# A change to a kernel

A Trainium2 kernel in Tile for eight cores. Each change is traced through the code before it is run; then its result is given, and at the end why.

## The inputs

From the reference program:

~~~python
D_MODEL = 1024
BATCH = 1
SEQ = 128
DEPTH = 1
DEC_BATCH = 1
DEC_SEQ = 1024
PAST_LEN = 128
GRID_W = 64
CHUNK = 128
D_G = 1024
G_HEADS = 8
G_DIM = D_G // G_HEADS
D_RNN = 1024
LRU_HEADS = 16
LRU_DIM = D_RNN // LRU_HEADS
CONV_W = 4
CONV_PAD_L = 2
LRU_C = 8.0
D_FF = 4 * D_MODEL
N_MOD = 6
EPS = 1e-6
SPLITS = [D_G, 2 * D_G, 2 * D_G + D_RNN, 2 * D_G + 2 * D_RNN, 2 * D_G + 2 * D_RNN + D_MODEL]
IN_COLS = 2 * D_G + 2 * D_RNN + 2 * D_MODEL
kernel_name = "hybrid_gmlp_rglru_diffusion_step"
_drawn_inputs = setup_float32
def setup_float32(seed: int = 0) -> dict:
    key = jax.random.key(0)
    ks = jax.random.split(key, 32)
    nrm = lambda k, s, sc: jax.random.normal(k, s, jnp.float32) * sc
    p_lam = jax.random.uniform(ks[20], (DEPTH, 2, D_RNN), jnp.float32, 0.9, 0.999)
    return {
        'x_prompt': nrm(ks[0], (BATCH, SEQ, D_MODEL), 1.0),
        'x_sample': nrm(ks[1], (DEC_BATCH, DEC_SEQ, D_MODEL), 1.0),
        'state_lru': nrm(ks[2], (DEC_BATCH, DEPTH, 2, D_RNN), 0.5),
        'c': nrm(ks[3], (DEC_BATCH, D_MODEL), 1.0),
        'c_ctx': nrm(ks[4], (D_MODEL,), 1.0),
        'w_ada': nrm(ks[5], (DEPTH, D_MODEL, N_MOD * D_MODEL), 0.5 * D_MODEL ** -0.5),
        'b_ada': nrm(ks[6], (DEPTH, N_MOD * D_MODEL), 0.01),
        'g_pre_mix': 1.0 + nrm(ks[7], (DEPTH, D_MODEL), 0.05),
        'g_post_mix': 1.0 + nrm(ks[8], (DEPTH, D_MODEL), 0.05),
        'g_pre_mlp': 1.0 + nrm(ks[9], (DEPTH, D_MODEL), 0.05),
        'g_post_mlp': 1.0 + nrm(ks[10], (DEPTH, D_MODEL), 0.05),
        'w_in': nrm(ks[11], (DEPTH, D_MODEL, IN_COLS), D_MODEL ** -0.5),
        'g_sgu': 1.0 + nrm(ks[12], (DEPTH, D_G), 0.05),
        'w_sp': nrm(ks[13], (DEPTH, G_HEADS, CHUNK, CHUNK), CHUNK ** -0.5),
        'b_sp': 1.0 + nrm(ks[14], (DEPTH, G_HEADS, CHUNK), 0.05),
        'conv_w': nrm(ks[15], (DEPTH, CONV_W, D_RNN), CONV_W ** -0.5),
        'conv_b': nrm(ks[16], (DEPTH, D_RNN), 0.01),
        'w_ra': nrm(ks[17], (DEPTH, 2, LRU_HEADS, LRU_DIM, LRU_DIM), LRU_DIM ** -0.5),
        'b_ra': nrm(ks[18], (DEPTH, 2, D_RNN), 0.1),
        'w_ri': nrm(ks[19], (DEPTH, 2, LRU_HEADS, LRU_DIM, LRU_DIM), LRU_DIM ** -0.5),
        'b_ri': nrm(ks[21], (DEPTH, 2, D_RNN), 0.1),
        'lam': jnp.log(p_lam) - jnp.log1p(-p_lam),
        'w_br_g': nrm(ks[22], (DEPTH, D_G, D_MODEL), D_G ** -0.5),
        'w_br_r': nrm(ks[23], (DEPTH, D_RNN, D_MODEL), D_RNN ** -0.5),
        'w_out': nrm(ks[24], (DEPTH, D_MODEL, D_MODEL), D_MODEL ** -0.5),
        'w_ff1': nrm(ks[25], (DEPTH, D_MODEL, D_FF), D_MODEL ** -0.5),
        'w_ff2': nrm(ks[26], (DEPTH, D_FF, D_MODEL), D_FF ** -0.5),
    }
def setup_float32(seed=0):
    import zlib
    import numpy as np
    out = dict(_drawn_inputs(seed))
    spreads = {}
    factors = {'state_lru': 7.429,
     'g_post_mix': 4.33,
     'g_pre_mlp': 3.628,
     'g_post_mlp': 4.108,
     'g_sgu': 7.947,
     'b_sp': 8.0,
     'b_ra': 2.868}
    for name, (base, spread) in spreads.items():
        noise = np.random.default_rng([zlib.crc32(name.encode()), seed]).standard_normal(out[name].shape)
        drawn = base * np.exp(spread * noise) if base else spread * noise
        out[name] = __import__('jax').numpy.asarray(drawn.astype(out[name].dtype))
    for name, factor in factors.items():
        out[name] = (out[name] * factor).astype(out[name].dtype)
    return out
def setup_inputs():
    return {k: jnp.asarray(v).astype(jnp.bfloat16) for k, v in setup_float32(0).items()}
~~~

## The kernel

This version passes the check below.

~~~python
from contextlib import ExitStack
from concourse import mybir, bass
from concourse.libnrt import PhysicalAddress, get_dma_mask_from_physical, logical_to_physical_core_id
from concourse.masks import make_identity
BF = mybir.dt.bfloat16
F32 = mybir.dt.float32
AF = mybir.ActivationFunctionType
OP = mybir.AluOpType
ET = mybir.EngineType
AX = ("core_a", "core_b", "hbm")
EPS = 1e-6
def input_shard_spec():
    return {
        "x_prompt": (None, AX, None),
        "x_sample": (None, AX, None),
        "c": (None, AX),
        "c_ctx": (AX,),
        "w_ada": (None, AX, None),
        "state_lru": (None, None, None, AX),
        "g_sgu": (None, AX),
        "w_sp": (None, AX, None, None),
        "b_sp": (None, AX, None),
        "conv_w": (None, None, AX),
        "conv_b": (None, AX),
        "w_ra": (None, None, AX, None, None),
        "b_ra": (None, None, AX),
        "w_ri": (None, None, AX, None, None),
        "b_ri": (None, None, AX),
        "lam": (None, None, AX),
        "w_ff1": (None, None, "hbm"),
        "w_ff2": (None, "hbm", None),
    }
def kernel(tc, ins, outs):
    nc = tc.nc
    P = 128
    NO = 144
    NH = (64, 80)
    HL = ((0, 64), (64, 144))
    FL = ((0, 96), (96, 144))
    SYNC = mybir.DependencyInfo(mybir.DependencyClass.Sync, mybir.DependencyReason.DATA)
    xp, xsamp = ins["x_prompt"][0], ins["x_sample"][0]
    out_p, out_s, out_st = outs[0][0], outs[1][0], outs[2][0, 0]
    with ExitStack() as es:
        cst = es.enter_context(tc.sbuf_pool(name="cst", bufs=1))
        big = es.enter_context(tc.sbuf_pool(name="big", bufs=1))
        ps = es.enter_context(tc.psum_pool(name="ps", bufs=1))
        def zbank(dt=F32, name="zb"):
            return ps.tile([P, 512 if dt == F32 else 1024], dt, name=name, tag="z", bufs=6)
        def sbank(shape, dt=F32, name="sbk"):
            return ps.tile(shape, dt, name=name, tag="s", bufs=2)
        xh = big.tile([P, 4, 8, 2 * NO], BF, name="xh", tag="xt")
        ss_all = cst.tile([P, 8, 9], F32, name="ss_all")
        ag_all = cst.tile([P, 8, 2, NO], BF, name="ag_all")
        yg_all = cst.tile([P, 8, NO], BF, name="yg_all")
        yr_all = cst.tile([P, 8, NO], BF, name="yr_all")
        h2p = [cst.tile([P, 8, n], BF, name=f"h2p{i}") for i, n in enumerate(NH)]
        fr = [cst.tile([P, 8, hi - lo], BF, name=f"fr{i}") for i, (lo, hi) in enumerate(FL)]
        st_all = cst.tile([2, 8, P], BF, name="st_all")
        tok_all = cst.tile([P, 8, 1], F32, name="tok_all")
        wbr2 = [big.tile([P, 8, 1024], BF, name=f"wb{i}") for i in range(2)]
        wbg, wbr = wbr2
        mod1_all = wbr[:, :, 0:64].bitcast(F32)
        mod2_all = wbr[:, :, 64:192].bitcast(F32)
        cc = es.enter_context(tc.collective(
            replica_groups=[list(range(8))], sems=19,
            shared_outs=[t[:] for t in (xh, ss_all, ag_all, yg_all, yr_all, *h2p, *fr, st_all, tok_all,
                                        *wbr2)]))
        sems = list(cc.sems)
        es.enter_context(tc.manual_schedule(engines={ET.PE, ET.Activation, ET.DVE, ET.Pool, ET.SP}))
        def allgather(dst, src, sem, pat="R p f -> S p R f"):
            inc = cc.remote_dma_broadcast_einops(dst[:], src[:], remote_sem=sem, repeat=pat)
            cc.wait_inc(sem, inc, acquire=[dst[:]])
        def alltoall(dst, src, sem, pat="R p S f -> S p R f"):
            inc = cc.remote_dma_broadcast_einops(dst[:], src[:], remote_sem=sem, rearrange=pat)
            cc.wait_inc(sem, inc, acquire=[dst[:]])
        def arms():
            for arm in tc.SwitchCoreId([ET.Pool], n=128):
                me = arm.logical % 8
                def target(r):
                    pd = logical_to_physical_core_id(arm.logical - me + r, arm.node_id_4 & 1, trn_type="TRN2")
                    pa = PhysicalAddress.from_phys(pd)
                    return dict(pid=pa.pnc, routing_id=pa.rid, dma_engine_mask=get_dma_mask_from_physical(arm.pa.phys, pd))
                yield me, target
        def to_partner(dst, src, sem):
            for me, target in arms():
                cc.remote_dma(dst[:], src, remote_sem=sem, **target(me ^ 1))
            cc.wait_inc(sem, 16, acquire=[dst[:]])
        chain = []
        def bigload(out, in_, depth=3, after=None):
            d = nc.sync.dma_start(out=out, in_=in_)
            if len(chain) >= depth:
                tc.add_manual_dep(d.ins, chain[-depth].ins.name, SYNC, reason="load depth")
            if after is not None:
                tc.add_manual_dep(d.ins, after.ins.name, SYNC, reason="leave the queues to the exchange")
            chain.append(d)
        U, V, XR, GR, GA, GB = range(6)
        rvb = cst.tile([56, P], BF, name="rvb")
        rv2 = cst.tile([13, P], BF, name="rv2")
        rv3 = cst.tile([24, P], BF, name="rv3", tag="rvb")
        cT = cst.tile([P, 2], BF, name="cT")
        wada = ins["w_ada"][0]
        ada1 = [big.tile([P, 1024], BF, name=f"ada1{m}", tag=f"w{6 + m}") for m in range(2)]
        xo_row = big.tile([P, 1024], BF, name="xo_row", tag="th2")
        xo_pr = big.tile([P, P], BF, name="xo_pr", tag="th3")
        with nc.allow_non_contiguous_dma("one value per partition"):
            nc.scalar.dma_start(out=cT[:, 0:1], in_=ins["c"].rearrange("o p -> p o"))
            nc.sync.dma_start(out=xo_row[:], in_=xsamp)
            nc.sync.dma_start(out=cT[:, 1:2], in_=ins["c_ctx"].rearrange("(p o) -> p o", o=1))
        nc.scalar.dma_start(out=xo_pr[:], in_=xp.rearrange("r (k p) -> (r k) p", p=P))
        nc.sync.dma_start(out=ada1[0][:], in_=wada[:, 0:1024])
        wsrc = ins["w_in"][0].rearrange("(k p) n -> p k n", p=P)
        win = [big.tile([P, 8, P], BF, name=f"win{m}", tag=f"w{m}") for m in range(6)]
        def load_w(m, after=None):
            bigload(win[m][:], wsrc[:, :, bass.ds(pid * 128 + m * 1024, 128)], after=after)
        nc.sync.dma_start(out=ada1[1][:], in_=wada[:, 1024:2048])
        pid = nc.sync.partition_id()
        load_w(XR)
        nc.sync.dma_start(out=rvb[0:48, :], in_=ins["b_ada"][0].rearrange("(k p) -> k p", p=P))
        nc.sync.dma_start(out=rvb[48:56, :], in_=ins["g_pre_mix"][0].rearrange("(k p) -> k p", p=P))
        nc.sync.dma_start(out=rv2[0:4, :], in_=ins["conv_w"][0])
        nc.sync.dma_start(out=rv2[4:5, :], in_=ins["conv_b"][:, :])
        nc.sync.dma_start(out=rv2[5:7, :], in_=ins["b_ra"][0])
        nc.sync.dma_start(out=rv2[7:9, :], in_=ins["b_ri"][0])
        ada2 = big.tile([P, 4096], BF, name="ada2", tag="ada2")
        def load_br(t, nm):
            src = ins[nm][0].rearrange("(k p) n -> p k n", p=P)
            for h in range(4):
                bigload(t[:, 2 * h:2 * h + 2], src[:, 2 * h:2 * h + 2])
        def late_loads(after):
            load_w(V, after)
            load_w(GA)
            load_w(U)
            for h in range(2):
                bigload(ada2[:, 2048 * h:2048 * h + 2048], wada[:, 2048 + 2048 * h:4096 + 2048 * h])
            load_w(GB)
            load_w(GR)
            for j, nm in enumerate(("g_post_mix", "g_pre_mlp", "g_post_mlp")):
                nc.sync.dma_start(out=rv3[8 * j:8 * j + 8, :], in_=ins[nm][0].rearrange("(k p) -> k p", p=P))
            load_br(wbg, "w_br_g")
        ident = cst.tile([P, P], BF, name="ident")
        make_identity(nc, ident[:])
        ones = cst.tile([P, P], BF, name="ones")
        nc.vector.memset(ones[:], 1.0)
        mhalf = cst.tile([P, 16], F32, name="mhalf")
        nc.vector.memset(mhalf[:], -0.5)
        epst = cst.tile([P, 1], F32, name="epst")
        nc.vector.memset(epst[:], EPS)
        quart = cst.tile([P, 1], F32, name="quart")
        nc.vector.memset(quart[:], 0.25)
        wblk = cst.tile([P, 4, P], BF, name="wblk")
        nc.vector.memset(wblk[:], 0.0)
        rowt = cst.tile([P, 256], BF, name="rowt")
        nc.vector.memset(rowt[:], 0.0)
        xrb = big.tile([P, 1158], BF, name="xrb", tag="xrb")
        nc.vector.memset(xrb[:, 0:2], 0.0)
        nc.vector.memset(xrb[:, 1026:1029], 0.0)
        nc.vector.memset(xrb[:, 1157:1158], 0.0)
        blk = big.tile([P, P], F32, name="blk", tag="L3")
        nc.gpsimd.memset(blk[:], 1.0)
        for sg, base in ((1, 0), (-1, 7)):
            nc.gpsimd.affine_select(out=blk[:], in_=blk[:], compare_op=OP.is_ge, fill=0.0, base=base,
                                    pattern=[[-8 * sg, 16], [0, 8]], channel_multiplier=sg)
        for gi, nm in enumerate(("w_ra", "w_ri")):
            for h in range(2):
                nc.gpsimd.dma_start(out=wblk[64 * h:64 * h + 64, 2 * gi:2 * gi + 2, 64 * h:64 * h + 64],
                                    in_=ins[nm][0, :, h].rearrange("d i j -> i d j"))
        nc.gpsimd.dma_start(out=rv2[9:11, :], in_=ins["state_lru"][0, 0])
        nc.gpsimd.dma_start(out=rv2[11:13, :], in_=ins["lam"][0])
        warm = cst.tile([P, 1], F32, name="warm")
        thc = cst.tile([P, 2], F32, name="thc")
        nc.scalar.activation(warm[:], epst[:], AF.Tanh)
        nc.scalar.activation(thc[:], cT[:], AF.Tanh, scale=0.5)
        nc.scalar.activation(warm[:], epst[:], AF.Sqrt)
        tch = cst.tile([P, 2], F32, name="tch")
        scT = cst.tile([P, 2], BF, name="scT")
        ssx = cst.tile([P, 2], F32, name="ssx")
        sxp = cst.tile([P, 1], F32, name="sxp")
        junk = big.tile([P, 1024], BF, name="junk", tag="L5")
        xhr = big.tile([P, 1024], BF, name="xhr", tag="L0")
        xhp = big.tile([P, P], BF, name="xhp", tag="L1")
        nc.vector.scalar_tensor_tensor(junk[:], xo_row[:], 1.0, xo_row[:], OP.mult, OP.mult, accum_out=ssx[:, 0:1])
        nc.vector.scalar_tensor_tensor(junk[:, 0:128], xo_pr[:], 1.0, xo_pr[:], OP.mult, OP.mult, accum_out=sxp[:])
        nc.vector.scalar_tensor_tensor(tch[:], thc[:], 1.0, cT[:], OP.add, OP.mult)
        nc.vector.tensor_scalar(scT[:], tch[:], 0.5, None, OP.mult)
        sps_ = sbank([P, 1], name="sps_")
        nc.tensor.matmul(sps_[:], lhsT=blk[:], rhs=sxp[:], start=True, stop=True)
        rsx = cst.tile([P, 2], F32, name="rsx")
        nc.scalar.activation(rsx[:, 0:1], ssx[:, 0:1], AF.Sqrt, scale=1.0 / 1024, bias=epst[:])
        nc.scalar.activation(rsx[:, 1:2], sps_[:], AF.Sqrt, scale=1.0 / 1024, bias=epst[:])
        nc.vector.reciprocal(rsx[:, 0:1], rsx[:, 0:1])
        nc.vector.tensor_scalar(xhr[:, 0:256], xo_row[:, 0:256], rsx[:, 0:1], None, OP.mult)
        nc.scalar.activation(xhr[:, 512:1024], xo_row[:, 512:1024], AF.Copy, scale=rsx[:, 0:1])
        nc.vector.reciprocal(rsx[:, 1:2], rsx[:, 1:2])
        nc.vector.tensor_scalar(xhp[:], xo_pr[:], rsx[:, 1:2], None, OP.mult)
        v1 = cst.tile([P, 56], F32, name="v1")
        cs = cst.tile([P, 2], F32, name="cs")
        ncs = cst.tile([P, 2], F32, name="ncs")
        def modpart(w, n, dst):
            for t in range(n):
                nc.tensor.matmul(dst[:, 2 * t:2 * t + 2], lhsT=w(t), rhs=scT[:], start=True, stop=True, skip_group_check=True)
        pm1 = sbank([P, 32], name="pm1")
        modpart(lambda t: ada1[t // 8][:, 128 * (t % 8):128 * (t % 8) + 128], 16, pm1)
        m1p = cst.tile([P, 32], F32, name="m1p", tag="mp")
        nc.vector.tensor_copy(m1p[:], pm1[:])
        allgather(mod1_all, m1p, sems[0])
        nc.vector.tensor_scalar(xhr[:, 256:512], xo_row[:, 256:512], rsx[:, 0:1], None, OP.mult)
        wps = sbank([P, P], name="wps")
        def keep_warm(n):
            for _ in range(n):
                nc.tensor.matmul(wps[:], lhsT=ident[:], rhs=ones[:], start=True, stop=True)
        xhs = big.tile([P, 4, 2 * NO], BF, name="xhs", tag="L2")
        xhs_v = xhs[:].rearrange("p j (k t) -> p (j k) t", t=NO)
        xo = big.tile([P, 8, NO], BF, name="xo")
        def rows_T(rows, pr, dst, after):
            tpp = sbank([P, P], BF, "tpp")
            nc.tensor.transpose(tpp[:], pr[:], ident[:])
            nc.vector.tensor_copy(dst[:, :, 128:144], tpp[:].rearrange("p (r k) -> p k r", k=8))
            for b in range(2):
                tp = zbank(BF)
                for kk in range(4):
                    nc.tensor.transpose(tp[:, 128 * kk:128 * kk + 128], rows[:, 512 * b + 128 * kk:512 * b + 128 * kk + 128], ident[:])
                for h in range(2):
                    j = 2 * b + h
                    d = (nc.scalar.copy if b else nc.vector.tensor_copy)(
                        dst[:, 2 * j:2 * j + 2, 0:128], tp[:, 256 * h:256 * h + 256].rearrange("p (k t) -> p k t", t=128))
                    after(j, d)
        def send_piece(j, d):
            allgather(xh[:, j], xhs[:, j], sems[(1, 15, 17, 18)[j]])
            if j == 3:
                late_loads(d)
        rows_T(xhr, xhp, xhs_v, send_piece)
        wsp = cst.tile([P, P], BF, name="wsp", tag="wsp")
        nc.gpsimd.dma_start(out=wsp[:], in_=ins["w_sp"][0, 0])
        nc.gpsimd.dma_start(out=rowt[0:1, 0:128], in_=ins["b_sp"][0])
        nc.gpsimd.dma_start(out=rowt[0:1, 128:256], in_=ins["g_sgu"][:, :])
        tpb = sbank([P, 56], BF, "tpb")
        nc.tensor.transpose(tpb[:], rvb[:], ident[0:56, 0:56])
        nc.vector.tensor_copy(v1[:], tpb[:])
        rows_T(xo_row, xo_pr, xo, lambda j, d: None)
        tpv2 = sbank([P, 13], BF, "tpv2")
        keep_warm(12)
        nc.tensor.transpose(tpv2[:], rv2[:], ident[0:13, 0:13])
        v2 = cst.tile([P, 35], F32, name="v2")
        lamt = cst.tile([P, 2], F32, name="lamt")
        convw, convb = v2[:, 24:28], v2[:, 28:29]
        hS = big.tile([P, 8, 1152], BF, name="hS", tag="hS")
        A1 = cst.tile([P, 8, 2], F32, name="A1")
        m1 = cst.tile([P, 16, 2], F32, name="m1", tag="ms")
        def modsum(dst, src, o):
            nc.vector.tensor_reduce(dst.rearrange("p n c -> p (n c)"), src.rearrange("p r n -> p n r"), mybir.AxisListType.X, OP.add)
            nc.vector.tensor_tensor(dst, dst, v1[:, o:o + dst.shape[1]].unsqueeze(2).broadcast_to(list(dst.shape)), OP.add)
        modsum(m1[:], mod1_all, 0)
        nc.vector.scalar_tensor_tensor(A1[:], m1[:, 8:16], 1.0, v1[:, 48:56].unsqueeze(2).broadcast_to([P, 8, 2]), OP.add, OP.mult)
        def modulate(j):
            src = [xh[:, j, :, NO * kk:NO * kk + NO] for kk in range(2)]
            for kk in range(2):
                k = 2 * j + kk
                nc.vector.tensor_scalar(hS[:, k, 0:1024].rearrange("p (r t) -> p r t", t=128), src[kk][:, :, 0:128],
                                        A1[:, k, 0:1], m1[:, k, 0:1], OP.mult, OP.add)
            for kk in range(2):
                k = 2 * j + kk
                dst = hS[:, k, 1024:1152].rearrange("p (r t) -> p r t", t=16)
                if j == 3:
                    nc.scalar.activation(dst, src[kk][:, :, 128:144], AF.Identity, scale=A1[:, k, 1:2], bias=m1[:, k, 1:2])
                else:
                    nc.vector.tensor_scalar(dst, src[kk][:, :, 128:144], A1[:, k, 1:2], m1[:, k, 1:2], OP.mult, OP.add)
        PIECES = ((0, 512), (512, 1024), (1024, 1152))
        def zpiece(m, lo, hi):
            zp = zbank()
            for k in range(8):
                nc.tensor.matmul(zp[:, 0:hi - lo], lhsT=win[m][:, k, :], rhs=hS[:, k, lo:hi], start=(k == 0), stop=(k == 7))
            return zp
        W = 1155
        xr_ps = {}
        def xr_mm(j):
            for i, (lo, hi) in enumerate(PIECES):
                if j == 0:
                    xr_ps[i] = zbank()
                for k in (2 * j, 2 * j + 1):
                    nc.tensor.matmul(xr_ps[i][:, 0:hi - lo], lhsT=win[XR][:, k, :], rhs=hS[:, k, lo:hi], start=(k == 0), stop=(k == 7))
        def xr_ev(j):
            lo, hi = PIECES[j]
            off = 2 + lo if lo < 1024 else 1029
            (nc.vector.tensor_copy if j == 1 else nc.scalar.copy)(xrb[:, off:off + hi - lo], xr_ps[j][:, 0:hi - lo])
        gv = big.tile([P, 9, P], BF, name="gv", tag="gv")
        gsq = big.tile([P, 9, P], BF, name="gsq", tag="gsq")
        ssv = cst.tile([P, 9], F32, name="ssv")
        v_ps = {}
        def v_mm(c):
            c0 = c // 4 * 4
            if c == c0:
                v_ps[c0] = zbank()
            for k in range(8):
                nc.tensor.matmul(v_ps[c0][:, 128 * (c - c0):128 * (c - c0) + 128], lhsT=hS[:, k, 128 * c:128 * c + 128],
                                 rhs=win[V][:, k, :], start=(k == 0), stop=(k == 7))
        def v_ev(c0, c1):
            nc.scalar.activation(gv[:, c0:c1], v_ps[c0][:, 0:128 * (c1 - c0)].rearrange("p (c f) -> p c f", f=P), AF.Gelu_apprx_tanh)
        dg = cst.tile([P, 4, P], BF, name="dg")
        hb = cst.tile([P, 4], F32, name="hb")
        sp = cst.tile([P, 8], F32, name="sp")
        def small_consts():
            nc.vector.tensor_copy(v2[:, 24:35], tpv2[:, 0:11])
            nc.vector.tensor_copy(lamt[:], tpv2[:, 11:13])
            lam = lamt[:]
            nc.vector.tensor_scalar(sp[:, 0:2], lam, -1.0, None, OP.mult)
            nc.vector.tensor_tensor(sp[:, 2:4], lam, sp[:, 0:2], OP.min)
            nc.scalar.activation(sp[:, 4:6], sp[:, 2:4], AF.Exp)
            nc.scalar.activation(sp[:, 6:8], sp[:, 4:6], AF.Ln, bias=1.0)
            nc.scalar.activation(warm[:], epst[:], AF.Gelu_apprx_tanh)
            for k in range(4):
                nc.vector.tensor_scalar(dg[:, k], ident[:], convw[:, k:k + 1], None, OP.mult)
            nc.vector.tensor_scalar(hb[:], v2[:, 29:33], 0.5, None, OP.mult)
        def decay_consts():
            nc.vector.scalar_tensor_tensor(cs[:], sp[:, 0:2], 0.0, sp[:, 6:8], OP.max, OP.add)
            nc.vector.tensor_scalar(ncs[:], cs[:], -4.0, None, OP.mult)
            nc.vector.tensor_scalar(cs[:], cs[:], -8.0, None, OP.mult)
        for j in range(4):
            modulate(j)
            xr_mm(j)
            if j == 0:
                small_consts()
            if j == 3:
                decay_consts()
                for i in range(3):
                    xr_ev(i)
        xc = big.tile([P, W], BF, name="xc", tag="xc")
        GP = ((0, 512), (512, 1024), (1024, W))
        def conv(j):
            lo, hi = GP[j]
            zp = zbank()
            for k in range(4):
                nc.tensor.matmul(zp[:, 0:hi - lo], lhsT=dg[:, k], rhs=xrb[:, lo + k:hi + k], start=(k == 0), stop=(k == 3))
            if j == 1:
                nc.scalar.activation(xc[:, lo:hi], zp[:, 0:hi - lo], AF.Identity, bias=convb)
            else:
                nc.vector.tensor_scalar(xc[:, lo:hi], zp[:, 0:hi - lo], convb, None, OP.add)
        th = [big.tile([P, W], F32, name=f"th{g}", tag=f"L{2 + g}") for g in range(2)]
        th += [big.tile([P, W], BF, name=f"th{g}", tag=f"th{g}") for g in (2, 3)]
        def gate(g, j):
            lo, hi = GP[j]
            gp = zbank()
            nc.tensor.matmul(gp[:, 0:hi - lo], lhsT=wblk[:, g, :], rhs=xc[:, lo:hi], start=True, stop=True)
            nc.scalar.activation(th[g][:, lo:hi], gp[:, 0:hi - lo], AF.Tanh, bias=hb[:, g:g + 1], scale=0.5)
        v_mm(8)
        for j in range(3):
            conv(j)
        v_mm(0)
        v_mm(1)
        gate(0, 0)
        gate(1, 0)
        v_mm(2)
        gate(2, 0)
        gate(3, 0)
        v_mm(3)
        gate(0, 1)
        gate(1, 1)
        v_ev(8, 9)
        v_mm(4)
        v_mm(5)
        gate(2, 1)
        gate(3, 1)
        v_ev(0, 4)
        v_mm(6)
        v_mm(7)
        for g in range(4):
            gate(g, 2)
        v_ev(4, 8)
        tpw = sbank([P, P], BF, "tpw")
        nc.tensor.transpose(tpw[:], wsp[:], ident[:])
        wspT = cst.tile([P, P], BF, name="wspT")
        nc.vector.tensor_copy(wspT[:], tpw[:])
        gps = sbank([P, P], name="gps")
        nc.tensor.matmul(gps[:], lhsT=ones[:], rhs=rowt[:, 128:256], start=True, stop=True)
        gbc = cst.tile([P, P], BF, name="gbc", tag="wsp")
        nc.vector.tensor_copy(gbc[:], gps[:])
        pm2 = sbank([P, 64], name="pm2")
        modpart(lambda t: ada2[:, 128 * t:128 * t + 128], 32, pm2)
        m2p = cst.tile([P, 64], F32, name="m2p", tag="mp")
        nc.vector.tensor_tensor(gsq[:], gv[:], gv[:], OP.mult)
        nc.vector.tensor_reduce(ssv[:], gsq[:], mybir.AxisListType.X, OP.add)
        allgather(ss_all, ssv, sems[2])
        vn = big.tile([P, 9, P], BF, name="vn", tag="vn")
        nc.gpsimd.tensor_tensor(vn[:], gv[:], gbc[:].unsqueeze(1).broadcast_to([P, 9, P]), OP.mult)
        nc.vector.tensor_copy(m2p[:], pm2[:])
        allgather(mod2_all, m2p, sems[3])
        for d in range(2):
            nc.vector.scalar_tensor_tensor(th[2 + d][:], th[2 + d][:], 1.0, xc[:], OP.add, OP.mult)
        av = [big.tile([P, W], F32, name=f"av{d}", tag=f"L{d}") for d in range(2)]
        ty = [big.tile([P, W], F32, name=f"ty{d}", tag=f"L{4 + d}") for d in range(2)]
        ag = big.tile([P, 8, 2, NO], BF, name="ag", tag="ag")
        yg = big.tile([P, 8, NO], BF, name="yg", tag="yg")
        yr = big.tile([P, 8, NO], BF, name="yr", tag="yr")
        gu = big.tile([P, 1152], BF, name="gu", tag="gu")
        def slots(t, lo, hi):
            return t[:, lo // 128:hi // 128, 0:128] if lo < 1024 else t[:, :, 128:144]
        def pview(ap, lo):
            return ap.rearrange("p (s t) -> p s t", t=128 if lo < 1024 else 16)
        for d in range(2):
            nc.scalar.activation(ty[d][:], th[d][:], AF.Exp, bias=cs[:, d:d + 1], scale=cs[:, d:d + 1])
        for d in range(2):
            nc.scalar.activation(av[d][:], th[d][:], AF.Exp, bias=ncs[:, d:d + 1], scale=ncs[:, d:d + 1])
        for idx in range(3):
            lo, hi = PIECES[idx]
            zp = zpiece(GA, lo, hi)
            nc.scalar.activation(slots(ag[:, :, 0], lo, hi), pview(zp[:, 0:hi - lo], lo), AF.Tanh, scale=0.5)
        def raw_u(idx):
            lo, hi = PIECES[idx]
            zp = zpiece(U, lo, hi)
            nc.vector.tensor_copy(gu[:, lo:hi], zp[:, 0:hi - lo])
        rv = cst.tile([P, 9], F32, name="rv")
        nc.vector.tensor_reduce(rv[:], ss_all[:].rearrange("p r c -> p c r"), mybir.AxisListType.X, OP.add)
        nc.vector.tensor_scalar(rv[:], rv[:], 1.0 / 1024, EPS, OP.mult, OP.add)
        nc.gpsimd.tensor_tensor(rv[:], rv[:], mhalf[:, 0:9], OP.pow)
        tpv3 = sbank([P, 24], BF, "tpv3")
        nc.tensor.transpose(tpv3[:], rv3[:], ident[0:24, 0:24])
        nc.vector.tensor_scalar(v2[:, 0:8], tpv3[:, 0:8], 0.5, None, OP.mult)
        nc.vector.tensor_copy(v2[:, 8:24], tpv3[:, 8:24])
        nc.vector.tensor_scalar(v1[:, 32:40], v1[:, 32:40], 1.0, None, OP.add)
        raw_u(0)
        raw_u(1)
        raw_u(2)
        for c in range(9):
            nc.vector.tensor_scalar(vn[:, c], vn[:, c], rv[:, c:c + 1], None, OP.mult)
        M4 = big.tile([P, 4, 64], F32, name="M4", tag="ggr")
        M2 = cst.tile([P, 32, 2], F32, name="M2", tag="ms")
        nc.gpsimd.tensor_tensor(M4[:], mod2_all[:, 0:4], mod2_all[:, 4:8], OP.add)
        nc.gpsimd.tensor_tensor(M4[:, 0:2], M4[:, 0:2], M4[:, 2:4], OP.add)
        nc.gpsimd.tensor_tensor(M4[:, 0], M4[:, 0], M4[:, 1], OP.add)
        nc.gpsimd.tensor_tensor(M2[:], M4[:, 0].rearrange("p (n c) -> p n c", c=2), v1[:, 16:48].unsqueeze(2).broadcast_to([P, 32, 2]), OP.add)
        worder = (6, 7, XR, V, GA, GB, U, GR)
        wout = [big.tile([P, 1024], BF, name=f"wout{k}", tag=f"w{k}") for k in worder[:4]]
        srco = ins["w_out"][0].rearrange("(k p) n -> p k n", p=P)
        for k in range(4):
            bigload(wout[k][:], srco[:, k])
        load_br(wbr, "w_br_r")
        coef = cst.tile([P, 3, 8, 2], F32, name="coef")
        def vecb(o):
            return v2[:, o:o + 8].unsqueeze(2).broadcast_to([P, 8, 2])
        for q, o, g in ((0, 0, 0), (1, 16, 8), (2, 24, 16)):
            nc.gpsimd.tensor_tensor(coef[:, q], M2[:, o:o + 8], vecb(g), OP.mult)
        sq = big.tile([P, 2, W], BF, name="sq", tag="xt")
        ggr = big.tile([P, 1152], BF, name="ggr", tag="ggr")
        for d in range(2):
            nc.scalar.activation(sq[:, d], ty[d][:], AF.Sqrt, scale=-0.25, bias=quart[:])
        def spatial(idx):
            lo, hi = PIECES[idx]
            c0, c1 = lo // 128, hi // 128
            n = c1 - c0
            zp = zbank()
            nc.tensor.matmul(zp[:, 0:128 * n], lhsT=ones[:], rhs=rowt[:, 0:128].unsqueeze(1).broadcast_to([P, n, P]), start=True, stop=False,
                             skip_group_check=True)
            for c in range(c0, c1):
                nc.tensor.matmul(zp[:, 128 * (c - c0):128 * (c - c0) + 128], lhsT=vn[:, c], rhs=wspT[:], start=False, stop=(c == c1 - 1),
                                 skip_group_check=True)
            return zp
        hv = [big.tile([P, W], BF, name=f"hv{d}", tag=f"L{2 + d}") for d in range(2)]
        def scan(d):
            a, b, h, h0 = av[d], ty[d], hv[d], v2[:, 33 + d:34 + d]
            if d == 0:
                nc.vector.tensor_tensor_scan(h[:, 0:1024], a[:, 0:1024], b[:, 0:1024], h0, OP.mult, OP.add)
                nc.vector.tensor_tensor_scan(h[:, 1027:W], a[:, 1027:W], b[:, 1027:W], 0.0, OP.mult, OP.add)
            else:
                nc.vector.tensor_tensor_scan(h[:, 1023::-1], a[:, 1023::-1], b[:, 1023::-1], h0, OP.mult, OP.add)
                nc.vector.tensor_tensor_scan(h[:, W - 1:1026:-1], a[:, W - 1:1026:-1], b[:, W - 1:1026:-1], 0.0, OP.mult, OP.add)
        def drive(d):
            nc.vector.scalar_tensor_tensor(ty[d][:], sq[:, d], 0.5e-6, th[2 + d][:], OP.max, OP.mult)
        drive(0)
        scan(0)
        nc.scalar.activation(gu[:], gu[:], AF.Gelu_apprx_tanh)
        for idx in range(3):
            lo, hi = PIECES[idx]
            zp = zpiece(GB, lo, hi)
            nc.scalar.activation(slots(ag[:, :, 1], lo, hi), pview(zp[:, 0:hi - lo], lo), AF.Tanh, scale=0.5)
        sps = [spatial(idx) for idx in range(3)]
        for idx in range(3):
            lo, hi = PIECES[idx]
            nc.vector.tensor_tensor(slots(yg, lo, hi), pview(gu[:, lo:hi], lo), pview(sps[idx][:, 0:hi - lo], lo), OP.mult)
        drive(1)
        alltoall(yg_all, yg, sems[5])
        alltoall(ag_all, ag, sems[4], "R p S j f -> S p R j f")
        for idx in range(3):
            lo, hi = PIECES[idx]
            zp = zpiece(GR, lo, hi)
            nc.scalar.activation(ggr[:, lo:hi], zp[:, 0:hi - lo], AF.Gelu_apprx_tanh)
        nc.scalar.activation(warm[:], epst[:], AF.Sqrt)
        scan(1)
        st2 = cst.tile([P, 2], BF, name="st2")
        nc.vector.tensor_tensor(hv[0][:, 0:1024], hv[0][:, 0:1024], hv[1][:, 0:1024], OP.add)
        nc.vector.tensor_copy(st2[:, 0:1], hv[0][:, W - 1:W])
        nc.vector.tensor_copy(st2[:, 1:2], hv[1][:, 1027:1028])
        nc.vector.tensor_tensor(hv[0][:, 1027:W], hv[0][:, 1027:W], hv[1][:, 1027:W], OP.add)
        for lo, hi in ((0, 1024), (1024, 1152)):
            o = lo if lo == 0 else 1027
            yr_op = nc.vector.tensor_tensor(slots(yr, lo, hi), pview(hv[0][:, o:o + hi - lo], lo), pview(ggr[:, lo:hi], lo), OP.mult)
        alltoall(yr_all, yr, sems[6])
        wout += [big.tile([P, 1024], BF, name=f"wout{k}", tag=f"w{k}") for k in worder[4:]]
        ff1 = big.tile([P, 8, 2048], BF, name="ff1")
        ff2 = [big.tile([P, 8, 1024], BF, name=f"ff2{h}", tag=("xt", "hS")[h]) for h in range(2)]
        src1 = ins["w_ff1"][0].rearrange("(k p) n -> p k n", p=P)
        src2 = ins["w_ff2"][0].rearrange("(k p) n -> p k n", p=P)
        for k in range(4, 7):
            bigload(wout[k][:], srco[:, k])
        bigload(wout[7][:], srco[:, 7], after=yr_op)
        for k in range(8):
            bigload(ff1[:, k], src1[:, k])
        for h in range(8):
            bigload(ff2[h // 4][:, 2 * (h % 4):2 * (h % 4) + 2], src2[:, 2 * h:2 * h + 2])
        cx = [big.tile([P, 8, NO], dt, name=f"cx{q}", tag=tg) for q, (dt, tg) in
              enumerate(((BF, "L4"), (BF, "L5"), (BF, "ag"), (BF, "xc")))]
        csrc = (coef[:, 0], M2[:, 8:16], coef[:, 1], coef[:, 2])
        for q in (0, 2, 1, 3):
            nc.gpsimd.tensor_copy(cx[q][:, :, 0:128], csrc[q][:, :, 0:1].broadcast_to([P, 8, 128]))
            nc.gpsimd.tensor_copy(cx[q][:, :, 128:144], csrc[q][:, :, 1:2].broadcast_to([P, 8, 16]))
        def full(dt, name, tag):
            return big.tile([P, 8, NO], dt, name=name, tag=tag)
        TB1, TB2 = full(BF, "tb1", "L0"), full(BF, "tb2", "L1")
        X1, TT = full(BF, "x1", "L2"), full(BF, "t", "L3")
        MGT, SQ = full(BF, "mg", "gu"), full(BF, "sq", "gv")
        H2 = [big.tile([P, 8, n], BF, name=f"h2{i}", tag=("vn", "gsq")[i]) for i, n in enumerate(NH)]
        def stage(lhs, rhs, nk, n, m0, m1):
            zp = zbank()
            for m in range(m0, m1):
                for k in range(nk):
                    nc.tensor.matmul(zp[:, (m - m0) * n:(m - m0 + 1) * n], lhsT=lhs(k, m), rhs=rhs(k), start=(k == 0), stop=(k == nk - 1))
            return zp[:, 0:(m1 - m0) * n].rearrange("p (m t) -> p m t", t=n)
        def cols(w):
            return lambda k, m: w[:, k, 128 * m:128 * m + 128]
        MG = (((0, 8),), ((0, 4), (4, 8)))
        def branch(t, w, src, j, i, g):
            (lo, hi), (m0, m1) = HL[i], MG[i][g]
            zv = stage(cols(w), lambda k: src[:, k, lo:hi], 8, hi - lo, m0, m1)
            nc.vector.scalar_tensor_tensor(t[:, m0:m1, lo:hi], ag_all[:, m0:m1, j, lo:hi], 1.0, zv, OP.add, OP.mult)
        def branch_r(i, g):
            (lo, hi), (m0, m1) = HL[i], MG[i][g]
            branch(TB2, wbr, yr_all, 1, i, g)
            nc.vector.tensor_tensor(MGT[:, m0:m1, lo:hi], TB1[:, m0:m1, lo:hi], TB2[:, m0:m1, lo:hi], OP.add)
        def ssum(lo, hi):
            sps = sbank([P, hi - lo], name="ssps")
            for m in range(8):
                nc.tensor.matmul(sps[:], lhsT=ones[:], rhs=SQ[:, m, lo:hi], start=(m == 0), stop=(m == 7))
            return sps
        def rstd(sps, tag):
            n = sps.shape[1]
            sd = cst.tile([P, n], F32, name=f"sd{tag}", tag="sd")
            r = cst.tile([P, n], BF, name=f"rst{tag}", tag="rst", bufs=2)
            nc.scalar.activation(sd[:], sps[:], AF.Sqrt, scale=1.0 / 1024, bias=epst[:])
            with nc.allow_low_precision("row scale, as the activations it scales"):
                nc.vector.reciprocal(r[:], sd[:])
            return r[:].unsqueeze(1).broadcast_to([P, 8, n])
        zo = {}
        def outproj(i, g):
            (lo, hi), (m0, m1) = HL[i], MG[i][g]
            zo[i, g] = stage(lambda k, m: wout[k][:, 128 * m:128 * m + 128], lambda k: MGT[:, worder_k(k), lo:hi], 8, hi - lo, m0, m1)
            nc.scalar.activation(SQ[:, m0:m1, lo:hi], zo[i, g], AF.Square, scale=0.5)
        def out_ev(i, g):
            (lo, hi), (m0, m1) = HL[i], MG[i][g]
            nc.vector.tensor_tensor(TT[:, m0:m1, lo:hi], zo[i, g], cx[0][:, m0:m1, lo:hi], OP.mult)
        def worder_k(k):
            return k
        def mid1(i, sps):
            lo, hi = HL[i]
            r = rstd(sps, f"a{i}")
            nc.vector.tensor_tensor(TT[:, :, lo:hi], TT[:, :, lo:hi], r, OP.mult)
            nc.vector.tensor_tensor(X1[:, :, lo:hi], TT[:, :, lo:hi], xo[:, :, lo:hi], OP.add)
            nc.scalar.activation(SQ[:, :, lo:hi], X1[:, :, lo:hi], AF.Square)
            nc.vector.tensor_tensor(TT[:, :, lo:hi], X1[:, :, lo:hi], cx[2][:, :, lo:hi], OP.mult)
        def mid2(i, sps):
            lo, hi = HL[i]
            r = rstd(sps, f"b{i}")
            nc.vector.tensor_tensor(TT[:, :, lo:hi], TT[:, :, lo:hi], r, OP.mult)
            nc.vector.tensor_tensor(H2[i][:], TT[:, :, lo:hi], cx[1][:, :, lo:hi], OP.add)
            to_partner(h2p[i], H2[i][:], sems[7 + i])
        ft2 = big.tile([P, 2, 16, NO], BF, name="ft2", tag="ada2")
        fto, ftp = ft2[:, 0], ft2[:, 1]
        nrl = [0]
        def ff1_group(ft, src, i, m0, m1):
            lo, hi = HL[i]
            n = hi - lo
            zv = stage(cols(ff1), lambda k: src[:, k], 8, n, m0, m1)
            nrl[0] += 1
            rl = big.tile([P, m1 - m0, n], BF, name=f"rl{n}", tag=("rl", "xrb")[nrl[0] % 2])
            nc.scalar.activation(rl[:], zv, AF.Relu)
            nc.vector.tensor_tensor(ft[:, m0:m1, lo:hi], rl[:], rl[:], OP.mult)
        for i in range(2):
            for g in range(len(MG[i])):
                branch(TB1, wbg, yg_all, 0, i, g)
        branch_r(0, 0)
        branch_r(1, 0)
        outproj(0, 0)
        out_ev(0, 0)
        branch_r(1, 1)
        sA1 = ssum(*HL[0])
        mid1(0, sA1)
        outproj(1, 0)
        outproj(1, 1)
        sA2 = ssum(*HL[0])
        out_ev(1, 0)
        mid2(0, sA2)
        out_ev(1, 1)
        tok = cst.tile([P, 1], F32, name="tok")
        nc.gpsimd.tensor_copy(tok[:], MGT[:, 7, 143:144])
        allgather(tok_all, tok, sems[12])
        sB1 = ssum(*HL[1])
        mid1(1, sB1)
        for m0 in (0, 8):
            ff1_group(fto, H2[0], 0, m0, m0 + 8)
        sB2 = ssum(*HL[1])
        mid2(1, sB2)
        for m0 in (0, 8):
            ff1_group(ftp, h2p[0], 0, m0, m0 + 8)
        for m0 in range(0, 16, 4):
            ff1_group(fto, H2[1], 1, m0, m0 + 4)
        x1row = big.tile([P, 2, 1024], BF, name="x1row", tag="L1")
        tp = zbank(BF)
        for k in range(8):
            nc.tensor.transpose(tp[0:96, 128 * k:128 * k + 128], X1[:, k, 0:96], ident[:])
        nc.scalar.copy(x1row[0:96, 0], tp[0:96, :])
        tp = zbank(BF)
        for k in range(8):
            o = 64 * (k // 4)
            nc.tensor.transpose(tp[o:o + 64, 128 * (k % 4):128 * (k % 4) + 128], X1[:, k, 80:144], ident[:])
        nc.scalar.copy(x1row[:, 1, 0:512], tp[:, 0:512])
        tps = sbank([2, P], BF, name="tps")
        nc.tensor.transpose(tps[:], st2[:], ident[:])
        strow = cst.tile([2, P], BF, name="strow")
        nc.vector.tensor_copy(strow[:], tps[:])
        allgather(st_all, strow, sems[11])
        for m0 in range(0, 16, 4):
            ff1_group(ftp, h2p[1], 1, m0, m0 + 4)
        nc.sync.dma_start(out=out_st.rearrange("s (r p) -> s r p", p=P), in_=st_all[:])
        yrow = [big.tile([96, 1024], BF, name="yrow0", tag="th2"), big.tile([128, 512], BF, name="yrow1", tag="th3")]
        for t in yrow:
            nc.gpsimd.tensor_copy(t[:, 0:8], tok_all[0:t.shape[0], :, 0])
        GB2 = full(BF, "gf", "gu")
        fs = [big.tile([P, 8, hi - lo], BF, name=f"fs{i}", tag=("yg", "vn")[i]) for i, (lo, hi) in enumerate(FL)]
        def ff2_mm(ft, j, m0, m1):
            lo, hi = FL[j]
            n = hi - lo
            zp = zbank()
            for m in range(m0, m1):
                for k in range(16):
                    nc.tensor.matmul(zp[:, (m - m0) * n:(m - m0 + 1) * n], lhsT=ff2[k // 8][:, k % 8, 128 * m:128 * m + 128], rhs=ft[:, k, lo:hi],
                                     start=(m == m0 and k == 0), stop=(k == 15), skip_group_check=True)
            return zp[:, 0:(m1 - m0) * n].rearrange("p (m t) -> p m t", t=n)
        def partner_mm(j, m0, m1, sem):
            nc.scalar.copy(fs[j][:, m0:m1], ff2_mm(ftp, j, m0, m1))
            if sem is not None:
                s0 = 0
                to_partner(fr[j][:, s0:m1], fs[j][:, s0:m1], sem)
        own_z = {}
        def own_mm(j, m0, m1):
            own_z[j, m0] = ff2_mm(fto, j, m0, m1)
        def own_ev(j, m0, m1):
            lo, hi = FL[j]
            zv = own_z[j, m0]
            nc.tensor.matmul(zv, lhsT=ident[:], rhs=fr[j][:, m0:m1], start=False, stop=True, skip_group_check=True)
            nc.scalar.activation(SQ[:, m0:m1, lo:hi], zv, AF.Square)
            nc.vector.tensor_tensor(GB2[:, m0:m1, lo:hi], zv, cx[3][:, m0:m1, lo:hi], OP.mult)
        def own_pe(j, ps2, m0, m1):
            lo, hi = (FL[0], (80, 144))[j]
            n = hi - lo
            sps, tp = ps2
            for o in ((0,), (0, 64))[j]:
                for m in range(m0, m1):
                    nc.tensor.matmul(sps[o:o + n, :], lhsT=SQ[:, m, lo:hi], rhs=ones[:, 0:1], start=(m == 0), stop=(m == 7),
                                     skip_group_check=True)
            for k in range(m0, m1):
                o, c = (0, k) if j == 0 else (64 * (k // 4), k % 4)
                nc.tensor.transpose(tp[o:o + n, 128 * c:128 * c + 128], GB2[:, k, lo:hi], ident[:])
        def send_rows(dst, src, sem):
            for me, target in arms():
                if me:
                    cc.remote_dma(dst[:, me], src, remote_sem=sem, **target(0))
                else:
                    inc = sum(target(r)["dma_engine_mask"].bit_count() for r in range(1, 8))
                    cc.wait_inc(sem, inc, acquire=[dst])
        def own_rows(j, ps2):
            sps, tp = ps2
            np_ = (96, 128)[j]
            r = cst.tile([P, 1], F32, name=f"rr{j}")
            nc.scalar.activation(r[0:np_, :], sps[0:np_, :], AF.Sqrt, scale=1.0 / 1024, bias=epst[0:np_, :])
            nc.vector.reciprocal(r[0:np_, :], r[0:np_, :])
            for h in range((2, 1)[j]):
                c = slice(512 * h, 512 * h + 512)
                nc.vector.scalar_tensor_tensor(yrow[j][:, c], tp[0:np_, c], r[0:np_, :], x1row[0:np_, j, c], OP.mult, OP.add)
                if j == 0:
                    send_rows(wbr2[0][0:96, :, c], yrow[0][:, c], sems[(13, 16)[h]])
                else:
                    send_rows(wbr2[1][:, :, c], yrow[1][:], sems[14])
        OS = out_s.rearrange("(r t) d -> t r d", t=128)
        OPR = out_p.rearrange("(r t) d -> t r d", t=16)
        t0 = sbank([P, 1], name="ssr"), None
        partner_mm(0, 0, 4, None)
        partner_mm(0, 4, 8, sems[9])
        own_mm(0, 0, 4)
        own_mm(0, 4, 8)
        own_ev(0, 0, 4)
        own_ev(0, 4, 8)
        partner_mm(1, 0, 4, None)
        partner_mm(1, 4, 8, sems[10])
        t0 = t0[0], zbank(BF)
        own_pe(0, t0, 0, 8)
        own_rows(0, t0)
        t1 = sbank([P, 1], name="ssr1"), zbank(BF)
        own_mm(1, 0, 4)
        own_ev(1, 0, 4)
        own_mm(1, 4, 8)
        own_ev(1, 4, 8)
        own_pe(1, t1, 0, 4)
        own_pe(1, t1, 4, 8)
        own_rows(1, t1)
        with tc.If(pid == 0):
            nc.sync.dma_start(out=OS[0:96, 0], in_=yrow[0][:])
            for h in range(2):
                c = slice(512 * h, 512 * h + 512)
                nc.sync.dma_start(out=OS[0:96, 1:8, c], in_=wbr2[0][0:96, 1:8, c])
            for own in (True, False):
                for h in range(2):
                    c, o = slice(512 * h, 512 * h + 512), 64 * h
                    r = 0 if own else slice(1, 8)
                    src = yrow[1] if own else wbr2[1][:, 1:8, 0:512]
                    nc.sync.dma_start(out=OS[96:128, r, c], in_=src[o + 16:o + 48])
                    nc.sync.dma_start(out=OPR[:, r, c], in_=src[o + 48:o + 64])
~~~

## The check

Each version is built for the chip and then run in the instruction-level simulator with its race detector on. The run must end, and the outputs must be finite and agree with the reference within bounds. A version can fail by a data race, a semaphore race, a deadlock, NaN or inf, wrong values, a read of memory that it has not written, or a refusal by the build. The simulator fills memory that was never written with NaN and refuses most reads of bytes that still belong to an earlier tile. Tile gives a tile its slot at its first write; tiles of one tag take their slots in the order in which the code first writes them, while other ready work may be reordered; a deadlock over slots is found when the kernel is built. The race detector takes semaphore waits and drains, with what follows from them, as order. Queue order serves between TensorE's matmuls and transposes, except in the row-tile case below; on another engine it does not order a compute instruction's write after an earlier compute instruction's read, whatever the distance. It also counts as data races, when nothing orders them, two engines on one PSUM bank and 32-partition quadrant, reads included; two matmuls from different row tiles of one tiling mode into one bank and quadrant; and two Pool instructions in which different Q7 cores both read or both write the same 16 partitions, the cores being counted from each operand's start partition. A wait on an engine's compute instruction covers its earlier compute instructions. Most reads of SBUF or PSUM bytes last written under another tensor's name are refused, padding included.

## Change 1, to the kernel above

~~~diff
--- before.py
+++ after.py
@@ -314,11 +314,19 @@
             nc.vector.scalar_tensor_tensor(cs[:], sp[:, 0:2], 0.0, sp[:, 6:8], OP.max, OP.add)
             nc.vector.tensor_scalar(ncs[:], cs[:], -4.0, None, OP.mult)
             nc.vector.tensor_scalar(cs[:], cs[:], -8.0, None, OP.mult)
+        xsq = big.tile([P, 8, NH[0]], BF, name="xsq", tag="L4")
+        nc.scalar.activation(xsq[:], xo[:, :, 0:NH[0]], AF.Square)
+        s1_ps = sbank([P, NH[0]], name="s1_ps")
+        s1 = big.tile([P, NH[0]], F32, name="s1", tag="rl")
         for j in range(4):
             modulate(j)
             xr_mm(j)
             if j == 0:
                 small_consts()
+            if j == 1:
+                for k in range(8):
+                    nc.tensor.matmul(s1_ps[:], lhsT=ones[:], rhs=xsq[:, k], start=(k == 0), stop=(k == 7))
+                nc.vector.tensor_copy(s1[:], s1_ps[:])
             if j == 3:
                 decay_consts()
                 for i in range(3):
@@ -525,15 +533,19 @@
             return zp[:, 0:(m1 - m0) * n].rearrange("p (m t) -> p m t", t=n)
         def cols(w):
             return lambda k, m: w[:, k, 128 * m:128 * m + 128]
-        MG = (((0, 8),), ((0, 4), (4, 8)))
-        def branch(t, w, src, j, i, g):
-            (lo, hi), (m0, m1) = HL[i], MG[i][g]
-            zv = stage(cols(w), lambda k: src[:, k, lo:hi], 8, hi - lo, m0, m1)
+        MG = (((0, 4), (4, 8)), ((0, 4), (4, 8)))
+        def branch_mm(w, src, i, m0, m1):
+            lo, hi = HL[i]
+            return stage(cols(w), lambda k: src[:, k, lo:hi], 8, hi - lo, m0, m1)
+        def branch_ev(t, j, i, m0, m1, zv):
+            lo, hi = HL[i]
             nc.vector.scalar_tensor_tensor(t[:, m0:m1, lo:hi], ag_all[:, m0:m1, j, lo:hi], 1.0, zv, OP.add, OP.mult)
-        def branch_r(i, g):
-            (lo, hi), (m0, m1) = HL[i], MG[i][g]
-            branch(TB2, wbr, yr_all, 1, i, g)
-            nc.vector.tensor_tensor(MGT[:, m0:m1, lo:hi], TB1[:, m0:m1, lo:hi], TB2[:, m0:m1, lo:hi], OP.add)
+            if j:
+                nc.vector.tensor_tensor(MGT[:, m0:m1, lo:hi], TB1[:, m0:m1, lo:hi], TB2[:, m0:m1, lo:hi], OP.add)
+        def branch_g(i, m0, m1):
+            branch_ev(TB1, 0, i, m0, m1, branch_mm(wbg, yg_all, i, m0, m1))
+        def branch_r(i, m0, m1):
+            branch_ev(TB2, 1, i, m0, m1, branch_mm(wbr, yr_all, i, m0, m1))
         def ssum(lo, hi):
             sps = sbank([P, hi - lo], name="ssps")
             for m in range(8):
@@ -581,21 +593,47 @@
             rl = big.tile([P, m1 - m0, n], BF, name=f"rl{n}", tag=("rl", "xrb")[nrl[0] % 2])
             nc.scalar.activation(rl[:], zv, AF.Relu)
             nc.vector.tensor_tensor(ft[:, m0:m1, lo:hi], rl[:], rl[:], OP.mult)
-        for i in range(2):
-            for g in range(len(MG[i])):
-                branch(TB1, wbg, yg_all, 0, i, g)
-        branch_r(0, 0)
-        branch_r(1, 0)
-        outproj(0, 0)
-        out_ev(0, 0)
-        branch_r(1, 1)
-        sA1 = ssum(*HL[0])
-        mid1(0, sA1)
+        branch_g(0, 0, 8)
+        branch_g(1, 0, 4)
+        branch_g(1, 4, 8)
+        branch_r(0, 0, 8)
+        branch_r(1, 0, 4)
+        for g in range(2):
+            outproj(0, g)
+            out_ev(0, g)
+        n0 = NH[0]
+        zr1 = zbank()
+        for m in range(4, 8):
+            for k in range(8):
+                nc.tensor.matmul(zr1[:, (m - 4) * NH[1]:(m - 3) * NH[1]], lhsT=wbr[:, k, 128 * m:128 * m + 128], rhs=yr_all[:, k, n0:NO],
+                                 start=(k == 0), stop=(k == 7))
+            if m == 5:
+                sA1 = ssum(*HL[0])
+        XT, T2 = TB1[:, :, 0:n0], TB2[:, :, 0:n0]
+        nc.vector.tensor_tensor(XT, TT[:, :, 0:n0], xo[:, :, 0:n0], OP.mult)
+        nc.scalar.activation(T2, TT[:, :, 0:n0], AF.Square)
+        rA = rstd(sA1, "a0")
+        rA1 = rA[:, 0]
+        branch_ev(TB2, 1, 1, 4, 8, zr1[:, 0:4 * NH[1]].rearrange("p (m t) -> p m t", t=NH[1]))
+        s23 = sbank([P, 2, n0], name="s23")
+        for q, src in enumerate((XT, T2)):
+            for m in range(8):
+                nc.tensor.matmul(s23[:, q], lhsT=ones[:], rhs=src[:, m], start=(m == 0), stop=(m == 7))
+        qA = cst.tile([P, n0], F32, name="qA")
+        nc.vector.tensor_tensor(qA[:], s23[:, 1], rA1, OP.mult)
+        nc.vector.tensor_tensor(TT[:, :, 0:n0], TT[:, :, 0:n0], rA, OP.mult)
+        nc.vector.scalar_tensor_tensor(qA[:], s23[:, 0], 2.0, qA[:], OP.mult, OP.add)
+        nc.vector.tensor_tensor(X1[:, :, 0:n0], TT[:, :, 0:n0], xo[:, :, 0:n0], OP.add)
+        nc.vector.tensor_tensor(qA[:], qA[:], rA1, OP.mult)
+        nc.vector.tensor_tensor(qA[:], qA[:], s1[:], OP.add)
+        rB = rstd(qA, "b0")
+        nc.vector.tensor_tensor(TT[:, :, 0:n0], X1[:, :, 0:n0], cx[2][:, :, 0:n0], OP.mult)
         outproj(1, 0)
         outproj(1, 1)
-        sA2 = ssum(*HL[0])
+        nc.vector.tensor_tensor(TT[:, :, 0:n0], TT[:, :, 0:n0], rB, OP.mult)
+        nc.vector.tensor_tensor(H2[0][:], TT[:, :, 0:n0], cx[1][:, :, 0:n0], OP.add)
+        to_partner(h2p[0], H2[0][:], sems[7])
         out_ev(1, 0)
-        mid2(0, sA2)
         out_ev(1, 1)
         tok = cst.tile([P, 1], F32, name="tok")
         nc.gpsimd.tensor_copy(tok[:], MGT[:, 7, 143:144])
~~~

### Trace

1. The diff, hunk by hunk.
 - Hunk 1a: new `xsq` [128,8,64] bf16 (tag `L4`), written by ScalarE from `xo`; new `s1_ps` (PSUM tag `s`); new `s1` [128,64] fp32 (tag `rl`).
 - Hunk 1b: at `j == 1`, eight matmuls into `s1_ps` and a VectorE copy to `s1`.
 - Hunk 2: `MG[0]` becomes two halves; `branch` splits into `branch_mm` and `branch_ev`; `branch_g` and `branch_r` now take `(i, m0, m1)`.
 - Hunk 3: the first half's middle is rewritten: `zr1` (tag `z`) with `sA1` issued inside it, `XT`/`T2` laid over `TB1`/`TB2`, `s23` (tag `s`), `qA` (cst, 256 B), and the `to_partner` on `sems[7]` written inline. `sA2`, `mid1(0, ...)` and `mid2(0, ...)` go.

2. `xsq`. Does `nc.scalar.activation(xsq[:], xo[:, :, 0:NH[0]], AF.Square)` have its input? The second `rows_T(xo_row, xo_pr, xo, ...)` writes columns 0:128 for all eight k, two per `after` call, and it stands above. The VectorE copies among them precede `modsum`, so ScalarE waits on nothing later than itself. Tag `L4` is then taken by `ty[0]`, whose Exp comes after the matmuls at `j == 1`; `cx[0]` follows. `xsq` needs 1024 B where `ty[0]` already sets 4620 B.

3. `s1_ps`. Tag `s` has two slots. The first writes run `sps_`, `pm1`, `tpp`, `tpb`, `tpp`, `wps`, `tpv2`, `s1_ps`, `tpw`, `gps`. `s1_ps` needs the slot of `wps`, whose last access is `keep_warm(12)`, before `tpv2`. `tpw` needs that of `tpv2`, read by `small_consts` at `j == 0`. `gps` needs that of `s1_ps`, freed by `nc.vector.tensor_copy(s1[:], s1_ps[:])`. Could PE and VectorE wait on each other at `j == 1`? PE needs `modulate(1)`, which VectorE issues before that copy, and `xsq`, which ScalarE issues before `small_consts`. No cycle.
 The accumulation has k=0 starting and k=7 stopping, into 64 fp32 columns of one bank.

4. `s1` in tag `rl`. It is live from `j == 1` to `nc.vector.tensor_tensor(qA[:], qA[:], s1[:], OP.add)`. The next user of the tag is in `ff1_group`: the first call makes `nrl[0]` 1 and takes `xrb`, the second makes it 2 and takes `rl`. Both calls are after `mid1(1, sB1)`, so `s1` is dead. `rl64` at 8·64·2 = 1024 B sets the slot size; `s1` uses 256 B.

5. Branch ranges. `branch_g(0,0,8)` fills 8·64 = 512 fp32, exactly one bank; `branch_g(1,0,4)` and `(1,4,8)` fill 320 each. `MGT[:, :, 0:64]` is complete after `branch_r(0,0,8)`. `MGT[:, 0:4, 64:144]` comes from `branch_r(1,0,4)`, and `MGT[:, 4:8, 64:144]` from `branch_ev(TB2, 1, 1, 4, 8, ...)`, where t=TB2, j=1, i=1. `outproj(0, g)` reads only columns 0:64, and `outproj(1, g)` is issued after that last `branch_ev`. Both halves of `MG[0]` are run by `for g in range(2)`, so `SQ` and `TT` are written for m=0..7 in columns 0:64. No other line indexes `MG`.

6. z slots, six. Order: g(0), g(1,a), g(1,b), r(0), r(1,a), outproj(0,0), outproj(0,1), `zr1`, outproj(1,0), outproj(1,1). The seventh takes the first's slot and the eighth the second's, both freed by `branch_ev` calls earlier on VectorE. The last two need the slots of g(1,b) and r(0), also evacuated. No cycle.

7. `zr1` with `ssum` inside. m=4 writes columns 0:80 and m=7 writes 240:320. The `if m == 5` stands after the k loop, so no group is open when `sA1` starts, and `sA1` is in another bank. Does each new `start` in `zr1` damage finished columns? The Trainium skill's PSUM page states that `first_mm` clears bits and not data, and finished groups receive no more additions. Closed. `sA1` waits for ScalarE's Squares of both halves, which wait only on PE work issued earlier.

8. `XT`/`T2`. `TB1[:, :, 0:64]` and `TB2[:, :, 0:64]` were last read by the `MGT` add of `branch_r(0,0,8)`. `T2` is a ScalarE write after a VectorE read; `XT` is a VectorE write after a VectorE read. Both go through tracked tiles, so the framework places the waits. Can `T2` collide with the later `branch_ev` on `TB2`? That one writes `[4:8, 64:144]`, disjoint columns. Both views lie in tiles that keep their own names. `XT` and `T2` read `TT` before it is scaled; `TT *= rA` must wait for ScalarE's Square, which is issued earlier and depends on neither `rA` nor `qA`.

9. `s23`. Tag `s` continues `tpv3`, `sA1`, `s23`, `sB1`, `sB2`. `sB1` wants the slot of `sA1`, released by the Sqrt in `rstd(sA1, "a0")`; `sB2` wants that of `s23`, released by the second `qA` op. The second q's `start` clears bits after the first group is complete, as in step 7. `tensor_tensor(qA[:], s23[:, 1], rA1, OP.mult)` and the `scalar_tensor_tensor` after it have one PSUM input each, within the one-PSUM-input rule of the same page.

10. `rstd`. `qA` is a tile with `shape[1]` = 64, so `rstd(qA, "b0")` works as with a PSUM tile. `rst` has two slots: a0, b0, a1, b1. a1 needs `rA` dead; its last use is `qA *= rA1`. `rA[:, 0]` picks the [128,64] row out of a broadcast whose middle step is zero. `sd` has one slot, freed by each reciprocal before the next Sqrt.

11. Arithmetic. `X1 = TT*rA + xo`, so the sum of squares is rA²·ΣTT² + 2rA·ΣTT·xo + Σxo². The code forms s23[1]·rA, then 2·s23[0] plus that, then times rA, then plus `s1`. Equal. The same bf16 `rA` serves both the sum and `X1`. Rounding of `XT`, `T2` and `xsq` to bf16 is about 2⁻⁹ per term and averages over 1024 terms. A negative root would need near-total cancellation of `TT*rA` against `xo`, which come from unrelated draws.

12. Exchange. `to_partner(h2p[0], H2[0][:], sems[7])` matches the removed `sems[7 + i]` at i=0 and still precedes the token. Does the token still cover reads of `wbg`/`wbr` before peers' rows land there? `tok` reads `MGT[:, 7, 143:144]`, written by the `branch_ev` behind `zr1`'s last matmuls, which are the last reads of `wbr`; reads of `wbg` come earlier on PE. It does.

13. Space. With each tile rounded to 32 B:
 - `big`: xt 18432, two wb 32768, ff1 32768, hS 18432, ada2 9216, w0–w7 16384, th2/th3 4672, xrb 2336, L0–L5 27840, xc 2336, gv/gsq/vn 6912, ag 4608, yg/yr/gu/ggr 9216, xo 2304, rl 1024: 189248.
 - `cst` before: 16192 for the shared tiles, 6944 for the rest: 23136. `qA` adds 256: 23392.
 The total is 212640 against about 208 KiB, that is about 212,800, leaving about 200 B. It fits, narrowly, if nothing unseen is reserved. PSUM stays at 6 + 2 banks.

14. Removed lines. `mid1(0)` had also written squares of `X1` to `SQ[:, :, 0:64]`; only `sA2` read them. `own_ev` rewrites `SQ` before `own_pe` reads it. `x1row` (tag `L1`) comes after the last `T2` read.

15. Weighing. No fault was met. The riskiest new access is ScalarE's `T2` over `TB2`; it is closed by the tracked read in the `MGT` add of `branch_r(0, 0, 8)` and by its columns being disjoint from the late `branch_ev`. The residual risk is the margin of about 200 B and the reformed sum's rounding. The forecast is that the version passes.

Verdict before the run: it passes the check (chance of passing: 86 in 100).

### Result

The version passed the check.

## Why change 1 passed

A near version deadlocked:

~~~text
concourse.bass_interp.DeadlockException: Deadlock detected!
Tile wout1_690 (needed by I-694, InstDMACopy from kernel.py::90) is waiting for a slot of tag 'w1' of pool 'big' (bufs=1); all of that tag's slots are held by win1_135.
Tile th3_405 (needed by I-469, InstActivation from kernel.py::351) is waiting for a slot of tag 'th3' (without tag= or offset=, a tile's tag is its name) of pool 'big' (bufs=1); all of that tag's slots are held by s1_330.
Tile zb_502 (needed by I-503, InstMatmult from kernel.py::350) is waiting for a slot of tag 'z' of pool 'ps' (bufs=6); all of that tag's slots are held by zb_406, zb_433, zb_467, zb_478, zb_481, zb_485.
[cut]
~~~

From that version to this one:

~~~diff
--- before.py
+++ after.py
@@ -318,5 +318,5 @@
         nc.scalar.activation(xsq[:], xo[:, :, 0:NH[0]], AF.Square)
         s1_ps = sbank([P, NH[0]], name="s1_ps")
-        s1 = big.tile([P, NH[0]], F32, name="s1", tag="th3")
+        s1 = big.tile([P, NH[0]], F32, name="s1", tag="rl")
         for j in range(4):
             modulate(j)
~~~

The weakest place was the slot that `s1` borrows for its long life. It is written at `j == 1` and last read by `nc.vector.tensor_tensor(qA[:], qA[:], s1[:], OP.add)`, late in the first half's middle. With bufs=1, no tile of the same tag may need its first write in between if that last read depends on it. Tag `rl` meets this: its next tile is made in the second `ff1_group` call, where `nrl[0]` is 2, and that follows the `qA` line.

The near version differs only in `tag="th3"`. There `xo_pr` held the slot before `s1`, and `th[3]` needs it for `gate(3, 0)`. The message says so: th3_405, needed by an InstActivation, waits while `s1_330` holds `th3`. `s1` cannot be released before the `qA` read, which depends on the gates through `hv`, `yr` and the branches, so the wait closes a cycle. The z line shows PSUM banks backing up, likely behind the stuck gate; the `wout1_690` line, where `win1_135` holds `w1`, is likely another consequence.

The check's text gives the rule that a tile takes its slot at first write, in code order within a tag; the message shows the slot still held by a tile that has a read to come.

On a chip. No chip run of this version is shown, and a pass in the simulator leaves that open.

The trace in hindsight. The forecast was right. Step 4 decided it: it found the next `rl` tile in the second `ff1_group` call, after the `qA` read.

Step 9 takes up tag `s` at `tpv3` and leaves out `pm2`, which comes between `gps` and `tpv3`; the order it gives is correct and its slots stand.

Step 11's "come from unrelated draws" is too strong: `TT` is computed from the same x rows that `xo` holds, through separately drawn weights, so that near-total cancellation does not occur is a judgement about the inputs, not a line of code. Step 13 rests on unseen builder reservations; the pass settles that the margin of about 200 B was enough in this build. The pass also settles the rounding doubt for these inputs in the simulator only.

To carry over. When a tile with a long life is put under a borrowed single-slot tag, list the tag's tiles by first write and check that the next one is needed only after the borrower's last read, and that this read does not depend on it.
